# A change to a kernel

A Trainium2 kernel in Tile. Each change is traced through the code before it is run; then its result is given, and at the end why.

## The inputs

From the reference program:

~~~python
D_MODEL = 1024
BATCH = 1
SEQ = 2048
DEPTH = 1
GRID_W = 64
CTX_LEN = 256
N_HEADS_A = 8
HEAD_DIM_A = 128
WIDTH_A = N_HEADS_A * HEAD_DIM_A
QKV_CONV = 3
CHUNK = 64
WIDTH_B = 1024
N_GROUPS_B = 8
CONV_B = 3
N_DIR = 2
SPLIT_SIZES = (3 * WIDTH_A, WIDTH_A, 2 * N_DIR * N_HEADS_A, WIDTH_B, WIDTH_B, WIDTH_B, WIDTH_B, D_MODEL, D_MODEL)
IN_COLS = sum(SPLIT_SIZES)
DN_ALPHA = (2.0 * DEPTH) ** 0.25
DN_BETA = (8.0 * DEPTH) ** -0.25
LN_EPS = 1e-5
RMS_EPS = 1e-6
L2_EPS = 1e-6
kernel_name = "hybrid_gdn_shortconv_dit_block"
_first_inputs = setup_inputs
_drawn_inputs = setup_inputs
def setup_inputs(seed: int = 0) -> dict:
    key = jax.random.key(seed)
    ks = jax.random.split(key, 20)
    f32 = jnp.float32
    nrm = lambda k, shape, s: jax.random.normal(k, shape, f32) * s
    dt = jnp.exp(jax.random.uniform(ks[9], (DEPTH, N_DIR, N_HEADS_A), f32, np.log(1e-3), np.log(1e-1)))
    return {
        "x": nrm(ks[0], (BATCH, SEQ, D_MODEL), 1.0),
        "c": nrm(ks[1], (BATCH, D_MODEL), 1.0),
        "ctx": nrm(ks[2], (BATCH, CTX_LEN, D_MODEL), 1.0),
        "c_ctx": nrm(ks[3], (D_MODEL,), 1.0),
        "w_mod": nrm(ks[4], (DEPTH, D_MODEL, 3 * D_MODEL), 0.5 * D_MODEL ** -0.5),
        "b_mod": nrm(ks[5], (DEPTH, 3 * D_MODEL), 0.01),
        "w_in": nrm(ks[6], (DEPTH, D_MODEL, IN_COLS), D_MODEL ** -0.5),
        "b_in": nrm(ks[7], (DEPTH, IN_COLS), 0.01),
        "conv_qkv_w": nrm(ks[8], (DEPTH, QKV_CONV, 3 * WIDTH_A), QKV_CONV ** -0.5),
        "a_log": jnp.log(jax.random.uniform(ks[10], (DEPTH, N_DIR, N_HEADS_A), f32, 1.0, 16.0)),
        "dt_bias": dt + jnp.log(-jnp.expm1(-dt)),
        "o_norm_w": 1.0 + nrm(ks[11], (DEPTH, HEAD_DIM_A), 0.01),
        "conv_b_w": nrm(ks[12], (DEPTH, CONV_B, WIDTH_B), CONV_B ** -0.5),
        "conv_b_b": nrm(ks[13], (DEPTH, WIDTH_B), 0.01),
        "w_a": nrm(ks[14], (DEPTH, WIDTH_A, D_MODEL), DN_BETA * WIDTH_A ** -0.5),
        "w_b": nrm(ks[15], (DEPTH, WIDTH_B, D_MODEL), DN_BETA * WIDTH_B ** -0.5),
        "w_out": nrm(ks[16], (DEPTH, D_MODEL, D_MODEL), DN_BETA * D_MODEL ** -0.5),
        "ln_g": 1.0 + nrm(ks[17], (DEPTH, D_MODEL), 0.01),
        "ln_b": nrm(ks[18], (DEPTH, D_MODEL), 0.01),
    }
def setup_inputs(seed=0):
    import zlib
    import numpy as np
    out = dict(_first_inputs(seed))
    spreads = {}
    factors = {'ctx': 8.0,
     'c_ctx': 8.0,
     'b_mod': 8.0,
     'b_in': 8.0,
     'a_log': 8.0,
     'dt_bias': 5.424,
     'o_norm_w': 8.0,
     'conv_b_b': 8.0,
     'ln_g': 5.75,
     'ln_b': 5.802}
    for name, (base, spread) in spreads.items():
        noise = np.random.default_rng([zlib.crc32(name.encode()), seed]).standard_normal(out[name].shape)
        drawn = base * np.exp(spread * noise) if base else spread * noise
        out[name] = __import__('jax').numpy.asarray(drawn.astype(out[name].dtype))
    for name, factor in factors.items():
        out[name] = (out[name] * factor).astype(out[name].dtype)
    return out
def setup_inputs(seed=0):
    import zlib
    import numpy as np
    out = dict(_drawn_inputs(seed))
    spreads = {}
    factors = {'o_norm_w': 200.0,
     'conv_b_b': 200.0,
     'ln_g': 170.495,
     'ln_b': 180.538,
     'conv_b_w': 14.899,
     'w_b': 3.656}
    for name, (base, spread) in spreads.items():
        noise = np.random.default_rng([zlib.crc32(name.encode()), seed]).standard_normal(out[name].shape)
        drawn = base * np.exp(spread * noise) if base else spread * noise
        out[name] = __import__('jax').numpy.asarray(drawn.astype(out[name].dtype))
    for name, factor in factors.items():
        out[name] = (out[name] * factor).astype(out[name].dtype)
    return out
~~~

## The kernel

This version passes the check below. Parts that the changes do not touch are left out, as marked.

~~~python
from contextlib import ExitStack, contextmanager
import concourse.bass as bass
import concourse.tile as tile
from concourse import mybir
from concourse.masks import make_identity
F32 = mybir.dt.float32
FR = mybir.dt.float32r
AF = mybir.ActivationFunctionType
ALU = mybir.AluOpType
PSUM = bass.MemoryType.PSUM
DRAM = bass.MemoryType.DRAM
AXX = mybir.AxisListType.X
P = 128
D = 1024
KT = 8
H = 8
NX = 16
NCH = 18
L2_EPS = 1e-6
RMS_EPS = 1e-6
LN_EPS = 1e-5
DN_ALPHA = 2.0 ** 0.25
NEG = -1.0e30
FILL = lambda i: {-3: 24, -2: 84, -1: 56}[i] if i < 0 else 24 if i < 16 else 24 if i < 25 else 27
JOBS = [("b", t) for t in (1, 2, 0, 3)] + [("a", g) for g in range(4)]
ORDER, LATE = "1675243", "43"
GROUPS = [[6, 7, 8, 9], [4, 5, 10, 11], [2, 3, 12, 13], [0, 1, 14, 15]]
def bc(ap, n):
    return ap.to_broadcast([ap.shape[0], ap.shape[1], n])
class Kern:
    def __init__(self, tc):
        self.tc = tc
# ... lines 33 to 38 stand in the diff
        make_identity(nc, ident)
        self.ident = ident
        def blk(name, pat, sl, n, scale=None, **kw):
            t = pool.tile([P, n], F32, name=name)
            nc.vector.reduce_sum(t, sl(ident.rearrange(pat, **kw)), axis=mybir.AxisListType.XY if n == 1 else AXX)
            return t
        one = lambda name, b, lo, hi: blk(name, "p (a b) -> p a b", lambda v: v[:, :, lo:hi], 1, b=b)
        self.m16 = [one("m16l", 32, 0, 16), one("m16h", 32, 16, 32)]
        self.m32 = [one("m32l", 64, 0, 32), one("m32h", 64, 32, 64)]
        self.m64 = [one("m64l", 128, 0, 64), one("m64h", 128, 64, 128)]
        i16 = pool.tile([P, 16], F32, name="i16")
        nc.vector.reduce_sum(i16, ident.rearrange("p (a b) -> p b a", b=16), axis=AXX)
        self.i16 = i16
        io = tmp.tile([P, 16], F32, name="io16")
        nc.gpsimd.iota(io, pattern=[[1, 16]], base=0, channel_multiplier=0, allow_small_or_imprecise_dtypes=True)
        idx = tmp.tile([P, 1], F32, name="idx16")
        pr = tmp.tile([P, 16], F32, name="pr16")
        nc.vector.tensor_tensor(out=pr, in0=i16, in1=io, op=ALU.mult)
        nc.vector.reduce_sum(idx, pr, axis=AXX)
        self.tri16 = []
        for d, op in ((0, ALU.is_gt), (1, ALU.is_lt)):
            t = pool.tile([P, 16], F32, name=f"tri{d}")
            nc.vector.tensor_scalar(out=t, in0=io, scalar1=idx, scalar2=None, op0=op)
            self.tri16.append(t)
        self.mask = []
        for d in range(2):
            cm, st = (-1, 1) if d == 0 else (1, -1)
            mk = pool.tile([P, P], F32, name=f"mask{d}")
            nc.gpsimd.memset(mk, 0.0)
            nc.gpsimd.affine_select(out=mk, in_=mk, compare_op=ALU.is_ge, fill=NEG, base=0,
                                    pattern=[[st, P]], channel_multiplier=cm)
            self.mask.append(mk)
    def gdn_pools(self, es):
        tc = self.tc
        self.gb = self.pool(es, "gb", 2)
        self.g2 = es.enter_context(tc.tile_pool(name="g2", bufs=2, reuse_waits="tile"))
        self.g1 = es.enter_context(tc.tile_pool(name="g1", bufs=1, reuse_waits="tile"))
        self.pg = es.enter_context(tc.tile_pool(name="pg", bufs=2, space=PSUM, reuse_waits="tile"))
        self.pi = es.enter_context(tc.tile_pool(name="pi", bufs=2, space=PSUM, reuse_waits="tile"))
        self.pst = es.enter_context(tc.tile_pool(name="pst", bufs=2, space=PSUM, reuse_waits="tile"))
        self.S = [self.g1.tile([P, H, P], F32, name=f"S{d}") for d in range(2)]
# ... lines 80 to 86 stand in the diff
    def visit_load_q(self, v):
        if v["latent"]:
            v["qT"] = self.g1.tile([P, H, P], F32, name="qT")
            self.nc.sync.dma_start(v["qT"], v["src"]["qT"])
    def visit_load2(self, v):
        nc, g2, d, ci = self.nc, self.g2, v["d"], v["n"]
        src = v["src"]
        v["kt"] = kt = g2.tile([P, H, P], F32, name="kt")
        nc.sync.dma_start(kt, src["k"])
        v["vh"] = g2.tile([P, H, P], F32, name="vh")
        nc.sync.dma_start(v["vh"], src["v"])
        nc.gpsimd.tensor_tensor(out=kt, in0=kt, in1=bc(v["kd8"].unsqueeze(2), P), op=ALU.mult)
    def visit_decay(self, v):
        nc, g2, d, ci = self.nc, self.g2, v["d"], v["n"]
        gcT = self.gc[:, ci, d * 8:d * 8 + 8]
        cj = self.cc[:, ci, d * 8:d * 8 + 8]
        gcb = v["gcb"]
        gl = gcb[:, :, 127 if d == 0 else 0]
        t8 = g2.tile([P, 8], F32, name="t8", bufs=4)
        nc.vector.scalar_tensor_tensor(out=t8, in0=gcT, scalar=-1.0, in1=gl, op0=ALU.mult, op1=ALU.add)
        nc.vector.tensor_scalar(out=t8, in0=t8, scalar1=0.0, scalar2=None, op0=ALU.min)
        yield
        v["kd8"] = kd8 = g2.tile([P, 8], F32, name="kd8", bufs=4)
        nc.scalar.activation(out=kd8, in_=t8, func=AF.Exp)
        v["d8"] = d8 = g2.tile([P, 8], F32, name="d8", bufs=4)
        nc.scalar.activation(out=d8, in_=gl, func=AF.Exp)
        if v["latent"]:
            v["qd"] = qd = g2.tile([P, H, P], F32, name="qd", bufs=3)
            nc.scalar.activation(out=qd, in_=gcb, func=AF.Exp)
        yield
        nc.vector.tensor_tensor(out=kd8, in0=kd8, in1=cj, op=ALU.mult)
# ... lines 118 to 123 stand in the diff
        yield
        nc.vector.tensor_tensor(out=gcb, in0=gcb, in1=bc(cj.unsqueeze(2), P), op=ALU.mult)
    def gram_load(self, v, name):
        v[name] = self.g2.tile([P, H, P], F32, name=name, bufs=3)
        if v["again"]:
            self.nc.sync.dma_start(v[name], v["keep"][name])
    def gram(self, v, name, rhs):
        nc = self.nc
        N, kT, keep = v[name], v["kT"], v["keep"][name]
        if v["again"]:
            nc.vector.tensor_tensor(out=N, in0=N, in1=v["gcb"], op=ALU.mult)
            return
        for g in range(2):
            hs = slice(4 * g, 4 * g + 4)
            kk = self.pg.tile([P, 4, P], F32, name="gram")
            for h in range(4 * g, 4 * g + 4):
                nc.tensor.matmul(kk[:, h - 4 * g, :], kT[:, h, :], rhs[:, h, :], start=True, stop=True)
            if v["latent"]:
                kc = self.g1.tile([P, 4, P], F32, name="zat", bufs=2)
                nc.scalar.copy(out=kc, in_=kk)
                nc.scalar.dma_start(keep[:, hs], kc)
            nc.vector.tensor_tensor(out=N[:, hs], in0=kk, in1=v["gcb"][:, hs], op=ALU.mult)
    def inv_base(self, v):
        nc, g2, d, N = self.nc, self.g2, v["d"], v["N"]
        v["n32"] = n32 = g2.tile([P, H, 32], F32, name="n32")
        for g in range(4):
            s = slice(32 * g, 32 * g + 32)
            nc.scalar.mul(out=n32[s], in_=N[s, :, s], mul=-1.0)
        yield
        n16 = g2.tile([P, H, 16], F32, name="n16")
        rows = lambda t: t.unsqueeze(1).to_broadcast([P, H, 16])
        nc.scalar.mul(out=n16, in_=n32[:, :, 0:16], mul=self.m16[0])
        yield
        nc.vector.scalar_tensor_tensor(out=n16, in0=n32[:, :, 16:32], scalar=self.m16[1], in1=n16, op0=ALU.mult, op1=ALU.add)
        nc.vector.tensor_tensor(out=n16, in0=n16, in1=rows(self.tri16[d]), op=ALU.mult)
        R = g2.tile([P, H, 16], F32, name="R16")
        nc.gpsimd.tensor_copy(out=R, in_=rows(self.i16))
        order = list(range(0, 15) if d == 0 else range(15, 0, -1))
        left = lambda j: slice(j + 1, 16) if d == 0 else slice(0, j)
        def row(j):
            c = left(j)
            w = c.stop - c.start
            t = g2.tile([P, H * 15], F32, name="rb", bufs=3)[:, 0:H * w].rearrange("p (h c) -> p h c", c=w)
            nc.vector.stream_shuffle(t, n16[:, :, c], [j] * 16 + [16 + j] * 16)
            return t
        yield
        nxt = row(order[0])
        for i, j in enumerate(order):
            t, c = nxt, left(j)
            nc.vector.tensor_tensor(out=t, in0=t, in1=bc(R[:, :, j:j + 1], c.stop - c.start), op=ALU.mult)
            if i < 14:
                nxt = row(order[i + 1])
            nc.vector.tensor_tensor(out=R[:, :, c], in0=R[:, :, c], in1=t, op=ALU.add)
            yield
        v["r32"] = r32 = g2.tile([P, H, 32], F32, name="r32")
        for hf in range(2):
            nc.scalar.mul(out=r32[:, :, 16 * hf:16 * hf + 16], in_=R, mul=self.m16[hf])
        yield
        v["r32t"] = r32t = g2.tile([P, H, 32], F32, name="r32t")
        nc.vector.transpose(self.fl(r32t), self.fl(r32))
    @staticmethod
    def fl(t):
        return t.rearrange("p h c -> p (h c)")
    def inv_w16(self, v):
        nc = self.nc
        wp = self.pi.tile([P, H, 32], F32, name="pinv")
        for h in range(H):
            for g in range(4):
                s = slice(32 * g, 32 * g + 32)
                nc.tensor.matmul(wp[s, h, :], v["n32"][s, h, :], v["r32t"][s, h, :], start=True, stop=True)
        v["w16"] = self.g2.tile([P, H, 32], F32, name="w16", bufs=1)
        with self.tc.high_priority(100):
            nc.scalar.copy(out=v["w16"], in_=wp)
# ... lines 197 to 220 left out
    def inv_w32(self, v):
# ... lines 222 to 227 left out
        for _, p2 in self.blocks(v["d"], 32):
            with self.tc.high_priority(100):
                nc.scalar.copy(out=w32[p2], in_=wp[p2])
    def inv_d32(self, v):
# ... lines 232 to 242 left out
        for p1, _ in blks:
# ... lines 244 to 266 left out
    def st_ks(self, v):
# ... lines 268 to 271 left out
        for g in range(2):
            ps = self.pst.tile([P, 4, P], F32, name="pst")
            for h in range(4 * g, 4 * g + 4):
                nc.tensor.matmul(ps[:, h - 4 * g, :], v["kT"][:, h, :], S[:, h, :], start=True, stop=True)
# ... lines 276 to 278 left out
    def st_v(self, v, g):
# ... lines 280 to 283 left out
        v["v2", g] = v2 = self.g2.tile([P, 4, P], F32, name="v2")
        with self.tc.high_priority(100):
            nc.scalar.copy(out=v2, in_=ps)
    def st_o(self, v, g):
        nc, S, v2 = self.nc, self.S[v["d"]], v["v2", g]
        if v["latent"]:
            po = self.pst.tile([P, 4, P], F32, name="pst")
            for h in range(4 * g, 4 * g + 4):
                j = h - 4 * g
                nc.tensor.matmul(po[:, j, :], v["qd"][:, h, :], S[:, h, :], start=True, stop=False)
                nc.tensor.matmul(po[:, j, :], v["QK"][:, h, :], v2[:, j, :], start=False, stop=True)
            v["o_cb"][0](g, po)
    def st_u(self, v, g):
        nc, S, v2 = self.nc, self.S[v["d"]], v["v2", g]
        pu = self.pst.tile([P, 4, P], F32, name="pst")
        for h in range(4 * g, 4 * g + 4):
            nc.tensor.matmul(pu[:, h - 4 * g, :], v["kt"][:, h, :], v2[:, h - 4 * g, :], start=True, stop=True)
# ... lines 301 to 306 left out
    def load_w(self, w, m):
        parts = [self.wp.tile([P, KT, P], FR, name=n) for n in ("wh", "wl")]
        for t, src in zip(parts, self.w_d[w][m]):
            self.nc.sync.dma_start(t.bitcast(F32), src)
        return parts
# ... lines 312 to 321 left out
    def build(self, I, out):
        tc, nc, es = self.tc, self.nc, self.es
        self.I = I
        x2 = I["x"][0]
        self.w_in = I["w_in"][0]
        es.enter_context(tc.tile_pool(name="edge", bufs=1, side="right")).tile([P, 24], F32, name="edge")
# ... lines 328 to 338 left out
        self.w_d = {w: [[dt(f"{w}{p}d{m}", [P, KT, P]) for p in "hl"] for m in range(8)] for w in ("w_b", "w_a")}
        self.za_d = [dt(f"zad{i}", [4, P, H, P]) for i in range(4)]
        self.ga_d = [dt(f"gad{i}", [H, P, 512]) for i in range(4)]
        self.gb_d = [dt(f"gbd{i}", [H, P, 512]) for i in range(4)]
        self.mb_d = [dt(f"mbd{i}", [H, P, 512]) for i in range(4)]
        self.mg_d = [dt(f"mgd{i}", [H, P, 512]) for i in range(4)]
        self.ya_d = [dt(f"yad{i}", [H, P, 512]) for i in range(4)]
# ... lines 346 to 361 left out
        e1, eb, ef, e2, ew = (ExitStack() for _ in range(5))
# ... lines 363 to 377 left out
    def pool(self, es, name, bufs=1, **kw):
        return es.enter_context(self.tc.tile_pool(name=name, bufs=bufs, reuse_waits="tile", **kw))
    def projections(self, es, eb, cp):
        nc, I = self.nc, self.I
# ... lines 382 to 432 left out
        with self.tc.manual_schedule(engines={mybir.EngineType.PE}):
            for _ in steps:
# ... lines 435 to 438 left out
        at = None if t else [self.hb[1][2 * b:2 * b + 2] for b in range(4)]
        return [y for b in (0, 2) for y in self.tokens(self.st, [x[b], x[b + 1]], not t, at and at[b:b + 2])]
    def units(self, pair):
# ... lines 442 to 448 left out
        def phase(name, opening):
            def go():
                if "es" in ph:
                    ph["es"].close()
                ph["es"] = ExitStack()
                opening(ph["es"])
            return go
        def add(c0, evac, bias=None):
            out.append(dict(c0=c0, evac=evac, bias=bias))
# ... lines 458 to 473 left out
        def branch(m):
# ... lines 475 to 498 left out
            def evac_z(i, j, src):
# ... lines 500 to 504 left out
                for dst, part in zip(self.yb_d[tts(j)], (yh.bitcast(F32), zs)):
# ... lines 506 to 518 left out
        def open_g(e):
            ph["ev"] = self.pool(e, "eg", 2)
            if pair == 1:
                for i, part in enumerate(self.decays(self.pool(e, "gt"))):
                    part() if i == 0 else self.later(7 * i, part)
        first = len(out)
        for seg, dst in ((5, self.gb_d), (4, self.ga_d), (None, self.za_d)):
            for m in range(0, 8, 2):
                def evac(i, j, src, seg=seg, dst=dst, m=m):
                    b = (24 + m if seg is None else bcol(seg, m)) + i
                    zs = ph["ev"].tile([P, 512], F32, name="c11") if (i, j) == (0, 0) else src
                    if seg is None:
# ... lines 531 to 537 left out
                add(3072 + m * P if seg is None else cols(seg, m), evac)
# ... lines 539 to 557 left out
    def prep_b(self, k):
# ... lines 559 to 561 left out
        put = lambda c, src, eng=None: self.split(*self.B[c, k], src, eng)
        put("1", b11)
        put("3", b22, nc.vector)
        sub(b11, b12, b11)
        put("2", b21)
        sub(b12, b22, b12)
        put("5", b11, nc.vector)
        put("7", b12)
        sub(b12, b22, b11)
        put("6", b12, nc.vector)
        sub(b12, b12, b21)
        put("4", b12)
# ... lines 574 to 584 left out
    def renew(self):
        nc = self.nc
        tiles = {}
# ... lines 588 to 593 left out
        for i, c in enumerate(ORDER):
# ... lines 595 to 598 left out
            yield
    def parts_of_w(self):
# ... lines 601 to 603 left out
        def part(w, m):
# ... lines 605 to 608 left out
            for dst, src in zip(self.w_d[w][m], (hi, lo)):
                nc.sync.dma_start(dst, src.bitcast(F32))
        for i in range(16):
            self.later(4 + 14 * i, lambda i=i: part(("w_b", "w_a")[i // 8], i % 8))
    def gate_rows(self, pool):
# ... lines 614 to 616 left out
        for i in range(17):
# ... lines 618 to 634 left out
            yield
    def strassen(self, units):
# ... lines 637 to 639 left out
        def load(u):
            u["raw"] = []
            for kh in range(2):
                raw = ap.tile([P, 4, 256], F32, name=f"raw{kh}", bufs=2)
                nc.sync.dma_start(raw, self.w_in[512 * kh:512 * kh + 512, u["c0"]:u["c0"] + 256].rearrange("(k p) n -> p k n", p=P))
                u["raw"].append(raw)
# ... lines 646 to 666 left out
        def unit(u, nxt):
# ... lines 668 to 677 left out
            def combine(c, ps):
# ... lines 679 to 681 left out
                elif c == "6":
                    nc.vector.tensor_tensor(out=t["u2"], in0=ps, in1=t["u2"], op=ALU.add)
                elif c == "7":
                    t["u3"] = tile("u3")
                    nc.vector.tensor_tensor(out=t["u3"], in0=ps, in1=t["u2"], op=ALU.add)
                elif c == "5":
# ... lines 688 to 690 left out
                elif c == "2":
                    evac(0, 0, ps)
                elif c == "4":
# ... lines 694 to 698 left out
            for j, c in enumerate(ORDER):
# ... lines 700 to 711 left out
                if nxt or c not in "243":
                    post()
                else:
                    self.pending.append(post)
                if "renew" in u:
                    next(u["renew"])
                if nxt:
                    if j == 0:
                        sums(nxt)
                    split(nxt, c)
# ... lines 722 to 726 left out
        yield
        for n, cur in enumerate(units):
            nxt = units[n + 1] if n + 1 < len(units) else None
            if nxt:
                load(nxt)
            unit(cur, nxt)
# ... lines 733 to 736 left out
        self.pending.append(units[-1]["close"])
    def later(self, n, fn):
        self.due.append((self.tick + n, fn))
    def run_due(self):
# ... lines 741 to 743 left out
        for _, fn in now:
            fn()
    def modulation(self, cp, wmp):
        nc, I = self.nc, self.I
# ... lines 748 to 776 left out
        parts = (1, 3, 5)
# ... lines 778 to 784 left out
        pr = [pd.tile([4, 512], F32, name="pd") for _ in range(4)]
        mm = nc.tensor.matmul
        sl = [slice(m * 512, (m + 1) * 512) for m in range(4)]
        for k in range(KT):
            if k in parts:
                wh, wl = (wmp.tile([P, 2048], FR, name=n, bufs=2) for n in ("wmh", "wml"))
                for m in range(4):
                    self.split(wh[:, sl[m]], wl[:, sl[m]], wm[k][:, sl[m]], nc.vector if m % 2 else None)
            for m in range(4):
                if k in parts:
                    mm(pr[m], cr4[:, k, :], wh[:, sl[m]], start=False, stop=False)
                    mm(pr[m][0:2], cr4[:, k, 0:2], wl[:, sl[m]], start=False, stop=False)
                else:
                    mm(pr[m], cs4[:, k, :], wm[k][:, sl[m]], start=(k == 0), stop=(k == KT - 1))
# ... lines 799 to 809 left out
        for m in range(4):
            if m % 2:
                nc.vector.tensor_copy(out=mrow[:, sl[m]], in_=pr[m])
            else:
                nc.scalar.copy(out=mrow[:, sl[m]], in_=pr[m])
# ... lines 815 to 836 left out
    def tokens(self, pool, srcs, act=False, xs=None):
        nc, n = self.nc, len(srcs)
        xs = xs or [[pool.tile([P, D], F32, name="xt", bufs=None if pool is self.st else 2)] for _ in srcs]
# ... lines 840 to 949 left out
    def logits(self, pair):
# ... lines 951 to 956 left out
        for j, parts in enumerate(((("1", 0), ("2", 4)), (("1", 0), ("5", 0), ("3", 4)))):
            ps = self.pd.tile([P, 512], F32, name="pd")
            seq = [(a, b) for c, k0 in parts for k in range(4)
# ... lines 960 to 964 left out
    def decays(self, g1):
        abT = self.abT
        nc, I = self.nc, self.I
        tl = lambda n: g1.tile([P, NCH, 16], F32, name=n)
        tt = nc.vector.tensor_tensor
        ts = lambda o, i, a, op, b=None, op1=None: (nc.vector.tensor_scalar(out=o, in0=i, scalar1=a, scalar2=b, op0=op, op1=op1)
                                                    if op1 is not None else
                                                    nc.vector.tensor_scalar(out=o, in0=i, scalar1=a, scalar2=None, op0=op))
        stt = nc.vector.scalar_tensor_tensor
        rate = g1.tile([P, 16], F32, name="rate")
        dtb = g1.tile([P, 16], F32, name="dtb")
        rows = lambda t: t.unsqueeze(1).to_broadcast([P, NCH, 16])
        xg, y, z, p = tl("xg"), tl("gy"), tl("gz"), tl("gp")
        def logs():
# ... lines 979 to 981 left out
            tt(out=xg, in0=abT[:, :, 0:16], in1=rows(dtb), op=ALU.add)
            stt(out=y, in0=xg, scalar=-1.0, in1=xg, op0=ALU.mult, op1=ALU.max)
            nc.scalar.activation(out=y, in_=y, func=AF.Exp, scale=-1.0)
            ts(z, y, 2.0, ALU.add)
            nc.vector.reciprocal(z, z)
            tt(out=z, in0=z, in1=y, op=ALU.mult)
            tt(out=y, in0=z, in1=z, op=ALU.mult)
            ts(p, y, 1.0 / 17.0, ALU.mult)
            for k in (15, 13, 11, 9, 7, 5, 3):
                stt(out=p, in0=p, scalar=1.0 / k, in1=y, op0=ALU.add, op1=ALU.mult)
            stt(out=p, in0=p, scalar=1.0, in1=z, op0=ALU.add, op1=ALU.mult)
            ts(xg, xg, 0.0, ALU.max)
            stt(out=p, in0=p, scalar=2.0, in1=xg, op0=ALU.mult, op1=ALU.add)
            stt(out=p, in0=p, scalar=-1.0, in1=rows(rate), op0=ALU.mult, op1=ALU.mult)
            nc.scalar.activation(out=y, in_=abT[:, :, 16:32], func=AF.Exp, scale=-1.0)
            ts(y, y, 1.0, ALU.add)
            nc.vector.reciprocal(y, y)
            rk = g1.tile([P, NCH, 8], F32, name="rk")
            ts(rk, self.ssk, L2_EPS, ALU.add)
            nc.vector.reciprocal(rk, rk)
            for d in range(2):
                tt(out=self.cc[:, :, 8 * d:8 * d + 8], in0=y[:, :, 8 * d:8 * d + 8], in1=rk, op=ALU.mult)
        def sums():
            gv = p.rearrange("p c (d h) -> p d c h", d=2)
            cs = self.pt.tile([P, 2, NCH, 8], F32, name="pt")
            for d in range(2):
                tr = g1.tile([P, P], F32, name=f"tri{d}")
                nc.gpsimd.memset(tr, 1.0)
                nc.gpsimd.affine_select(out=tr, in_=tr, compare_op=ALU.is_ge, fill=0.0, base=0,
                                        pattern=[[1 - 2 * d, P]], channel_multiplier=2 * d - 1)
                nc.tensor.matmul(cs[:, d], tr, gv[:, d], start=True, stop=True)
            nc.vector.tensor_copy(out=self.gc.rearrange("p c (d h) -> p d c h", d=2), in_=cs)
            nc.scalar.activation(out=self.ngam, in_=self.gc, func=AF.Exp)
            ts(self.ngam, self.ngam, -1.0, ALU.mult)
        def turn():
            flat = self.gc.rearrange("p c h -> p (c h)")
            for i in range(3):
                tp = self.pt.tile([96, P], F32, name="pt")
                nc.tensor.transpose(tp, flat[:, 96 * i:96 * i + 96], self.ident)
                row = g1.tile([96, P], F32, name="gcrow", bufs=2)
                nc.vector.tensor_copy(out=row, in_=tp)
                nc.sync.dma_start(self.gc_d[6 * i:6 * i + 6, :].rearrange("c (h t) -> (c h) t", t=P), row)
        return [logs, sums, turn]
    def window(self, es, settle):
        tc, nc, I = self.tc, self.nc, self.I
        fa = es.enter_context(tc.tile_pool(name="fa", bufs=1, side="right", reuse_waits="tile"))
        fe = es.enter_context(tc.tile_pool(name="fe", bufs=2, side="right", reuse_waits="tile"))
        self.gk = self.pool(self.ek, "gk", side="right")
        cur = {k: (fa.tile([P, 512], FR, name=f"ah{k}"), fa.tile([P, 512], FR, name=f"al{k}")) for k in range(KT)}
        got = {}
        def fetch(job, k):
            if job[0] == "b":
                for t, src in zip(cur[k], self.yb_d[job[1]]):
                    nc.sync.dma_start(t.bitcast(F32), src[k])
            else:
                got[k] = fe.tile([P, 512], F32, name="yr", bufs=8)
                nc.sync.dma_start(got[k], self.ya_d[job[1]][k])
        def feed(job, k, eng=None):
            if job[0] == "b":
                fetch(job, k)
            else:
                self.split(*cur[k], got.pop(k), eng)
        def ahead(job, m):
            gt = fe.tile([P, 512], F32, name="gt")
            if job[0] == "b":
                nc.sync.dma_start(gt, self.gb_d[job[1]][m])
                return gt, None
            mt = fe.tile([P, 512], F32, name="mt")
            for i, c in enumerate(GROUPS[job[1]][::2]):
                sl = slice((c % 4) * P, (c % 4) * P + 256)
                nc.sync.dma_start(gt[:, 256 * i:256 * i + 256], self.ga_d[c // 4][m][:, sl])
                nc.sync.dma_start(mt[:, 256 * i:256 * i + 256], self.mb_d[c // 4][m][:, sl])
            return gt, mt
        def evac(job, m, ps, gt, mt):
# ... lines 1056 to 1062 stand in the diff
        self.job_at, self.tail = 0, False
        for k in range(KT):
            fetch(jobs[0], k)
        w0 = self.load_w("w_b", 0)
        while self.pending:
            self.pending.pop(0)()
        settle()
        pd = self.pf
        def fillers():
            mm = nc.tensor.matmul
            fed, w = True, [w0]
            for jn, job in enumerate(jobs):
                nxt = jobs[jn + 1] if jn + 1 < len(jobs) else None
                self.job_at = jn
                if self.tail:
                    yield
                while not ready(job):
                    yield True
                W = "w_b" if job[0] == "b" else "w_a"
                if not fed:
                    w = [self.load_w(W, 0)]
                    for k in range(KT):
                        fetch(job, k)
                    if not self.tail:
                        yield True
                    if job[0] == "a":
                        for k in range(KT):
                            feed(job, k, nc.vector if self.tail and k % 2 else None)
                fed = False
                for m in range(8):
                    ps = pd.tile([P, 512], F32, name="pf")
                    wh, wl = w.pop(0)
# ... lines 1095 to 1103 stand in the diff
                    for k in range(KT):
                        ah, al = cur[k]
                        mm(ps, wh[:, k, :], ah, start=(k == 0), stop=False)
                        yield
                        mm(ps, wh[:, k, :], al, start=False, stop=False)
                        yield
                        mm(ps, wl[:, k, :], ah, start=False, stop=(k == KT - 1))
                        if m == 7 and fed:
                            feed(nxt, k, nc.vector if self.tail and k % 2 else None)
                        if k < KT - 1:
                            yield
                    evac(job, m, ps, *end)
                    yield
        def src(d, n):
            tt, b = n // 4, n % 4
            s = dict(kT=self.kT_d[tt][b], k=self.k_d[tt][b], v=self.v_d[tt][b],
                     gc=self.gc_d[n, d * 1024:(d + 1) * 1024].partition_broadcast(P))
            if tt < 4:
                s["qT"] = self.qT_d[tt][b]
            return s
        order = [[16, 17] + list(range(16)), [17, 16] + list(range(15, -1, -1))]
        late = []
        def o_cb(n, again):
            op = {}
            def ahead():
                for g in range(2 if again else 0):
                    op[g] = self.g1.tile([P, 4, P], F32, name="op", bufs=2)
                    nc.sync.dma_start(op[g], self.o_d[n][:, 4 * g:4 * g + 4])
            def cb(g, po):
                hs = slice(4 * g, 4 * g + 4)
                ot = self.g1.tile([P, 4, P], F32, name="ot", bufs=4)
                if not again:
                    nc.scalar.copy(out=ot, in_=po)
                    nc.scalar.dma_start(self.o_d[n][:, hs], ot)
                else:
                    nc.vector.tensor_tensor(out=ot, in0=po, in1=op[g], op=ALU.add)
                    late.append((n, hs, ot))
            return cb, ahead
        vs, seen = [], set()
        for s in range(18):
            for d in range(2):
                n = order[d][s]
                vs.append(dict(d=d, n=n, latent=n < 16, first=s == 0, src=src(d, n), o_cb=o_cb(n, n < 16 and n in seen),
                               again=n < 16 and n in seen,
                               keep=dict(N=self.kk_d[n], QK=self.kq_d[n]) if n < 16 else dict(N=None, QK=None)))
                seen.add(n)
        nv = len(vs)
        fil = fillers()
        def dense(n):
            for _ in range(n):
                if next(fil, None):
                    return
        ET = mybir.EngineType
        with tc.manual_schedule(engines={ET.PE, ET.DVE, ET.Activation, ET.Pool, ET.SP}):
            norms, sol, turned = iter(()), iter(()), []
            def go(it, n=1):
                for _ in range(n):
                    next(it, None)
# ... lines 1162 to 1183 stand in the diff
                    self.visit_load2(v1)
                    self.inv_w16(v1)
                if v2 and v2["latent"]:
# ... lines 1187 to 1197 stand in the diff
                    self.st_v(v0, 1)
                go(sol)
                if v1:
                    self.inv_x16(v1)
                go(dec)
# ... lines 1203 to 1208 stand in the diff
                go(sol, 2)
                if v0:
                    self.st_u(v0, 0)
                if v1:
                    self.inv_w32(v1)
                go(dec)
# ... lines 1215 to 1220 stand in the diff
                    turned.append((n, parts))
                go(norms)
                go(sol, 2)
                if i >= -1:
# ... lines 1225 to 1235 stand in the diff
                    self.inv_w64(v1)
                go(norms)
                go(sol, 9)
                go(dec)
                if i < -1:
                    dense(FILL(i) - FILL(i) // 2)
                if v3:
                    self.gram(v3, "N", v3["kT"])
# ... lines 1244 to 1258 stand in the diff
        shp = list(x.shape)
        y = pool.tile(shp, F32, name="nry", bufs=2)
        t = pool.tile(shp, F32, name="nrt", bufs=1)
        I32 = mybir.dt.int32
        nc.vector.tensor_scalar(out=y.bitcast(I32), in0=x.bitcast(I32), scalar1=-0.5, scalar2=float(0x5F3759DF), op0=ALU.mult, op1=ALU.add)
        for _ in range(3):
            nc.vector.scalar_tensor_tensor(out=t, in0=y, scalar=-0.5, in1=y, op0=ALU.mult, op1=ALU.mult)
            nc.vector.tensor_tensor(out=t, in0=t, in1=x, op=ALU.mult)
            nc.vector.scalar_tensor_tensor(out=y, in0=t, scalar=1.5, in1=y, op0=ALU.add, op1=ALU.mult)
        return y
    def norm(self, n, parts):
# ... lines 1270 to 1275 stand in the diff
                nc.scalar.activation(out=jk, in_=o[:, j, :], func=AF.Square, accum_out=ms[:, hs.start + j:hs.start + j + 1])
            yield
        e8 = g2.tile([P, H], F32, name="e8")
        nc.vector.tensor_scalar(out=e8, in0=self.ssq[:, n, :], scalar1=L2_EPS, scalar2=RMS_EPS * P, op0=ALU.add, op1=ALU.mult)
        nc.vector.scalar_tensor_tensor(out=ms, in0=ms, scalar=1.0 / P, in1=e8, op0=ALU.mult, op1=ALU.add)
        ms = self.rsqrt(g2, ms)
        yield
        for hs, o in parts:
            for j in range(4):
                nc.scalar.mul(out=o[:, j, :], in_=o[:, j, :], mul=ms[:, hs.start + j:hs.start + j + 1])
            yield
    def norm_out(self, n, parts):
# ... lines 1288 to 1301 stand in the diff
        wo = I["w_out"][0]
        vec, gp, mm = nc.vector, nc.gpsimd, nc.tensor.matmul
        po = self.pool(es, "po", 6, space=PSUM)
        bo = self.pool(es, "bo")
        self.B = B = {}
        for c in ORDER:
            for k in range(4):
                B[c, k] = bo.tile([P, 512], FR, name=f"oh{c}{k}"), bo.tile([P, 512], FR, name=f"ol{c}{k}")
        bank = lambda: po.tile([P, 512], F32, name="po")
        def go(n):
            for _ in range(n):
                next(fil, None)
        eo = ExitStack()
        gate = self.pool(eo, "og").tile([P, D], F32, name="gate")
        st = self.pool(eo, "ow", 5)
        er = ExitStack()
        rp = self.pool(er, "or")
        rows = rp.tile([3, D], F32, name="rows")
        ones = rp.tile([3, P], F32, name="ones")
        nc.vector.memset(ones, 1.0)
        nc.sync.dma_start(rows[0:2], self.gate_d)
        nc.sync.dma_start(rows[2:3], I["b_mod"][:, 2048:3072])
        go(24)
        for hf in range(2):
            cs = slice(512 * hf, 512 * hf + 512)
            pg = bank()
            mm(pg, ones, rows[:, cs], start=True, stop=True)
            nc.scalar.mul(out=gate[:, cs], in_=pg, mul=0.5)
        er.close()
        def operands():
            b = {}
            def load(k, i):
                j, kk = ((0, k), (1, k), (1, k + 4), (0, k + 4))[i]
                b[k, i] = st.tile([P, 512], F32, name="ow")
                nc.scalar.dma_start(b[k, i], wo[kk * P:kk * P + P, 512 * j:512 * j + 512])
            sub = lambda o, x, y: vec.tensor_tensor(out=o, in0=x, in1=y, op=ALU.subtract)
            for i in range(4):
                load(0, i)
            yield
            for k in range(4):
                b11, b12, b22, b21 = b4 = [b.pop((k, i)) for i in range(4)]
                put = lambda c, src, eng=None: self.split(*B[c, k], src, eng)
                for i, t in enumerate(b4):
                    cs = slice(512, D) if i in (1, 2) else slice(0, 512)
                    (gp if i % 2 else vec).tensor_tensor(out=t, in0=t, in1=gate[:, cs], op=ALU.mult)
                    yield
                if k < 3:
                    for i in range(5 - 4):
                        load(k + 1, i)
                put("1", b11)
                yield
                put("3", b22, vec)
                yield
                sub(b11, b12, b11)
                put("2", b21)
                yield
                sub(b12, b22, b12)
                put("5", b11, vec)
                yield
                put("7", b12)
                yield
                sub(b12, b22, b11)
                put("6", b12, vec)
                yield
                sub(b12, b12, b21)
                put("4", b12)
                yield
                if k < 3:
                    for i in range(5 - 4, 4):
                        load(k + 1, i)
        for _ in operands():
            go(9)
        eo.close()
        units = [(gi, p) for gi in range(4) for p in range(2)]
        pools = [self.pool(es, "o0")]
        A, raw, src = {}, {}, {}
        def load(u):
            gi, p = units[u]
            raw[u] = [pools[u % 2].tile([P, 4, 256], F32, name=f"raw{kh}") for kh in range(2)]
            for kh in range(2):
                nc.sync.dma_start(raw[u][kh], self.mg_d[gi][4 * kh:4 * kh + 4, :, 256 * p:256 * p + 256].rearrange("k p n -> p k n"))
# ... lines 1383 to 1387 left out
        def sums(u, eng):
# ... lines 1389 to 1392 left out
            for e, o, a, b, op in ((eng, s1, a21, a22, ALU.add), (vec, s2, s1, a11, ALU.subtract),
                                   (eng, s3, a11, a21, ALU.subtract), (vec, s4, a12, s2, ALU.subtract)):
                if u or o is not s2:
# ... lines 1396 to 1403 left out
        for _ in fil:
            pass
        ew.close()
        pools.append(self.pool(es, "o1"))
# ... lines 1408 to 1416 left out
        for u, (gi, p) in enumerate(units):
            more = u + 1 < len(units)
            n = GROUPS[gi][2 * p] * P
# ... lines 1420 to 1430 left out
            def put(i, j):
                o = part(t, i, j)
                vec.bn_stats(ls[:, i, j], o)
                left[i] -= 1
                if left[i]:
                    return
                mv = op.tile([P, 2], F32, name="lnmv")
                vec.bn_aggr(mv, ls[:, i].rearrange("p a b -> p (a b)"))
                nc.scalar.activation(out=mv[:, 1:2], in_=mv[:, 1:2], func=AF.Sqrt, bias=self.eps_ln)
                vec.reciprocal(mv[:, 1:2], mv[:, 1:2])
                for j in range(2):
                    cs = slice(512 * j, 512 * j + 512)
                    o = part(t, i, j)
                    stt(out=o, in0=o, scalar=mv[:, 0:1], in1=lng[:, cs], op0=ALU.subtract, op1=ALU.mult)
                    stt(out=o, in0=o, scalar=mv[:, 1:2], in1=lnb[:, cs], op0=ALU.mult, op1=ALU.add)
                    nc.sync.dma_start(out2[n + i * P:n + i * P + P, cs], o)
            kept = {}
            for j, c in enumerate(ORDER):
# ... lines 1449 to 1459 left out
                elif c == "6":
                    tt(out=u2, in0=ps, in1=u2, op=ALU.add)
                elif c == "7":
                    tt(out=u3, in0=ps, in1=u2, op=ALU.add)
                elif c == "5":
                    tt(out=z, in0=ps, in1=u3, op=ALU.add)
                    add_x(1, 1, z)
                    put(1, 1)
                    add_x(0, 1, u2)
                    add_x(1, 0, u3)
                elif c == "2":
                    add_x(0, 0, ps)
                    put(0, 0)
                elif c == "4":
                    tt(out=u3, in0=u3, in1=ps, op=ALU.subtract)
                    put(1, 0)
                else:
                    tt(out=u2, in0=ps, in1=u2, op=ALU.add)
                    put(0, 1)
# ... lines 1479 to 1482 left out
_INS = ["x", "c", "ctx", "c_ctx", "w_mod", "b_mod", "w_in", "b_in", "conv_qkv_w", "a_log", "dt_bias", "o_norm_w",
        "conv_b_w", "conv_b_b", "w_a", "w_b", "w_out", "ln_g", "ln_b"]
# ... lines 1485 to 1500 left out
~~~

## The check

Each version is built for the chip and then run in the instruction-level simulator with its race detector on. The run must end, and the outputs must be finite and agree with the reference within bounds. A version can fail by a data race, a semaphore race, a deadlock, NaN or inf, wrong values, a read of memory that it has not written, or a refusal by the build. The simulator fills memory that was never written with NaN and refuses most reads of bytes that still belong to an earlier tile. Tile gives a tile its slot at its first write; tiles of one tag take their slots in the order in which the code first writes them, while other ready work may be reordered; a deadlock over slots is found when the kernel is built.

## Change 1, to the kernel above

~~~diff
--- before.py
+++ after.py
@@ -33,6 +33,7 @@
         self.nc = tc.nc
         self.es = ExitStack()
         self.due, self.tick, self.phase_of, self.pending, self.tail = [], 0, {}, [], False
+        self.hold, self.early = [], True
     def consts(self, pool, tmp):
         nc = self.nc
         ident = pool.tile([P, P], F32, name="ident")
@@ -80,7 +81,7 @@
     def visit_load(self, v):
         nc, g2 = self.nc, self.g2
         src = v["src"]
-        v["kT"] = self.gk.tile([P, H, P], F32, name="kT", bufs=3)
+        v["kT"] = self.gk.tile([P, H, P], F32, name="kT", bufs=4)
         nc.sync.dma_start(v["kT"], src["kT"])
         v["gcb"] = self.gb.tile([P, H, P], F32, name="gcb")
         nc.sync.dma_start(v["gcb"].rearrange("p h t -> p (h t)"), src["gc"])
@@ -118,6 +119,7 @@
         for h in range(H):
             nc.vector.scalar_tensor_tensor(out=gcb[:, h, :], in0=gcb[:, h, :], scalar=gcT[:, h:h + 1], in1=self.mask[d],
                                            op0=ALU.subtract, op1=ALU.min)
+        yield
         nc.scalar.activation(out=gcb, in_=gcb, func=AF.Exp)
         if v["latent"]:
             nc.gpsimd.tensor_tensor(out=qd, in0=qd, in1=v["qT"], op=ALU.mult)
@@ -1056,7 +1058,8 @@
             nc.vector.scalar_tensor_tensor(out=gt, in0=gt, scalar=1.0, in1=ps, op0=ALU.add, op1=ALU.mult)
             if job[0] == "a":
                 (nc.vector if self.tail else nc.gpsimd).tensor_tensor(out=gt, in0=gt, in1=mt, op=ALU.add)
-            nc.sync.dma_start((self.mb_d if job[0] == "b" else self.mg_d)[job[1]][m], gt)
+            put = lambda: nc.sync.dma_start((self.mb_d if job[0] == "b" else self.mg_d)[job[1]][m], gt)
+            put() if self.tail or self.early else self.hold.append(put)
         jobs = JOBS
         done = set()
         ready = lambda j: j[0] == "b" or done.issuperset(GROUPS[j[1]])
@@ -1095,9 +1098,10 @@
                     end = ahead(job, m)
                     if m < 7:
                         w.append(self.load_w(W, m + 1))
-                    elif nxt is not None and ready(nxt):
+                    elif fed:
+                        w.append(self.load_w("w_b" if nxt[0] == "b" else "w_a", 0))
+                    if m == 6 and nxt is not None and ready(nxt):
                         fed = True
-                        w.append(self.load_w("w_b" if nxt[0] == "b" else "w_a", 0))
                         if nxt[0] == "a":
                             for k in range(KT):
                                 fetch(nxt, k)
@@ -1162,22 +1166,27 @@
             def turn():
                 for n, parts in turned:
                     self.norm_out(n, parts)
-                    done.add(n)
+                    self.hold.append(lambda n=n: done.add(n))
                 turned.clear()
+            shelf = []
+            def ship(all=False):
+                for fn in shelf + (self.hold if all else []):
+                    fn()
+                shelf[:] = [] if all else self.hold
+                self.hold.clear()
+            self.visit_load(vs[0])
             for i in range(-3, nv):
                 get = lambda k: vs[i + k] if 0 <= i + k < nv else None
-                v0, v1, v2, v3 = get(0), get(1), get(2), get(3)
+                v0, v1, v2, v3, v4 = (get(k) for k in range(5))
                 dec = self.visit_decay(v3) if v3 else iter(())
+                self.early = i < -1
                 if i < -1:
                     dense(FILL(i) // 2)
                 if v0:
                     self.st_ks(v0)
                     v0["o_cb"][1]()
                 if v3:
-                    self.visit_load(v3)
                     self.gram_load(v3, "N")
-                if v2 and v2["latent"]:
-                    self.gram_load(v2, "QK")
                 go(sol, 2)
                 go(norms)
                 if v1:
@@ -1187,11 +1196,14 @@
                     self.gram(v2, "QK", v2["qT"])
                 if i == -1 or v2 and v2["again"] or not v2:
                     dense(8)
-                if v3:
-                    self.visit_load_q(v3)
+                ship()
                 go(sol, 2)
                 if v1:
                     self.inv_d16(v1)
+                if v3:
+                    self.visit_load_q(v3)
+                if v4:
+                    self.visit_load(v4)
                 go(sol)
                 if v0:
                     self.st_v(v0, 0)
@@ -1203,6 +1215,7 @@
                 turn()
                 if i >= -1:
                     dense(4)
+                ship()
                 go(sol, 2)
                 if v0:
                     self.st_o(v0, 0)
@@ -1215,6 +1228,9 @@
                 go(sol, 2)
                 if v0:
                     self.st_o(v0, 1)
+                if v3 and v3["latent"]:
+                    self.gram_load(v3, "QK")
+                ship()
                 if late:
                     n, parts = late[0][0], [late.pop(0)[1:], late.pop(0)[1:]]
                     norms = self.norm(n, parts)
@@ -1225,11 +1241,13 @@
                     dense(4)
                 if v0:
                     self.st_u(v0, 1)
+                go(dec)
                 if v1:
                     self.inv_d32(v1)
+                ship()
+                go(norms)
+                go(sol, 2)
                 go(dec)
-                go(norms)
-                go(sol, 9)
                 if i >= -1:
                     dense(8)
                 if v1:
@@ -1244,15 +1262,18 @@
                     sol = self.inv_base(v3)
                 if i == -1 or v3 and v3["again"] or not v3:
                     dense(8)
+                ship()
                 if v1:
                     self.inv_d64(v1)
                 go(sol, 2)
                 go(norms)
                 if i == -1 or not v3 or not v3["again"]:
                     dense(8)
-                go(sol)
+            ship()
+            ship(True)
             go(norms, 9)
             turn()
+            ship(True)
             return fil
     def rsqrt(self, pool, x):
         nc = self.nc
@@ -1270,6 +1291,9 @@
         nc = self.nc
         g1, g2 = self.g1, self.g2
         ms = g2.tile([P, H], F32, name="ms")
+        self.za = [g1.tile([P, 4, P], F32, name="zat", bufs=2) for _ in parts]
+        for (hs, _), za in zip(parts, self.za):
+            nc.sync.dma_start(za, self.za_d[n // 4][n % 4][:, hs, :])
         for hs, o in parts:
             for j in range(4):
                 jk = g1.tile([P, P], mybir.dt.bfloat16, name="jk")
@@ -1288,14 +1312,12 @@
         nc, g1 = self.nc, self.g1
         gi, = [g for g in range(4) if n in GROUPS[g]]
         sl = slice(GROUPS[gi].index(n) * P, GROUPS[gi].index(n) * P + P)
-        for hs, o in parts:
-            za = g1.tile([P, 4, P], F32, name="zat", bufs=2)
-            nc.sync.dma_start(za, self.za_d[n // 4][n % 4][:, hs, :])
+        for (hs, o), za in zip(parts, self.za):
             tp = self.pg.tile([P, 4, P], F32, name="gram")
             for j in range(4):
                 nc.tensor.transpose(tp[:, j, :], o[:, j, :], self.ident)
             nc.vector.scalar_tensor_tensor(out=za, in0=tp, scalar=self.cvT[:, 104:105], in1=za, op0=ALU.mult, op1=ALU.mult)
-            nc.sync.dma_start(self.ya_d[gi][hs, :, sl].rearrange("h p t -> p h t"), za)
+            self.hold.append(lambda hs=hs, za=za: nc.sync.dma_start(self.ya_d[gi][hs, :, sl].rearrange("h p t -> p h t"), za))
     def final(self, es, ew, x2, out2, fil):
         nc, I = self.nc, self.I
         self.tail = True
~~~

### Trace

1. Hunks in order.
- `__init__`: adds `self.hold` and `self.early`.
- `visit_load`: `kT` goes from 3 to 4 buffers (pool `gk`, 4 KiB each).
- `visit_decay`: one more `yield` before the `gcb` Exp.
- `evac`: the `gt` store is either immediate or appended to `hold`.
- `fillers`: `fed` and the `yr` fetches move to m == 6; the next job's weights stay at m == 7.
- Loop: `ship`, `shelf`, delayed `done.add`, `vs[0]` loaded before the loop, `visit_load(v4)`, later `visit_load_q(v3)`, `gram_load(v3, "QK")` after `st_o(v0, 1)`, one more `go(dec)`, fewer `go(sol)`.
- `norm`/`norm_out`: `zat` loads move to the first norm segment; the `ya_d` stores are held.

2. `kT`. Visit k is loaded at i = k-4 and takes the slot of k-4. That tile is read last in `st_ks(v0)`, issued at the top of the same iteration. Live afterwards: v1, v2, v3, v4, which is 4 slots. `vs[0]` is loaded before the loop, `vs[1]` at i=-3, and `vs[35]` at i=31; `get(4)` is None from i=32. Each is loaded before its `visit_decay` runs.

3. `gcb`, 2 slots. Visit k overwrites k-2, which is v2 when v4 loads. Its last reader is `gram(v2, "QK", ...)`, written above `visit_load(v4)`. `inv_base`, still running for v2, reads `N` and not `gcb`. At i=-2, `vs[2]` takes `vs[0]`'s slot; `vs[0]` is not latent and ended with its N gram. This closes.

4. `visit_decay` now has 5 segments. `go(dec)` stands after `inv_x16`, after `inv_w32`, before `inv_d32`, after the new `go(sol, 2)`, and after `go(sol, 9)`: 5 calls, all before `gram(v3, "N")`. Segment 4 reads `qT`, loaded well before it. `qT` has one slot, and `gram(v2, "QK", v2["qT"])` precedes the new load.

5. `inv_base`: 3 yields, 15 in the loop, 1 after `r32`, so 20 segments. Calls before `sol` is replaced: 2 at the iteration's end, then 2+2+1+1+2+2+2+2+2+9, total 27. `r32t` is therefore written before the next iteration's `inv_w16`.

6. `QK`, 3 slots: the new load takes v0's, freed by `st_o(v0, 1)` just above. Could it read `keep` before it is written? The tightest pair is index 19 (n=8, first) and 20 (n=8, again). At i=17, `gram(v2=19, "QK")` issues the scalar-queue store, and `gram_load(v3=20, "QK")` comes later in the same body. The DMA page of the Trainium skill says queue order does not order two DMAs and a semaphore wait is needed; the tracked write-then-read of the same DRAM tile supplies it.

7. `zat`, 2 slots. Index 20's norm starts at i=20; the last `kc` in this tag is from i=17. For a norm begun at i, the five `go(norms)` calls (after `turned.append`, before the new `go(sol, 2)`, after `inv_w64`, end, next top) finish both multiplies. At i+1 `turn()` runs `norm_out` and holds two stores plus `done`. The ship after `dense(4)` shelves them, and the ship after `gram_load(v3, "QK")` issues them. Only then does the next norm set `self.za` and load. So each SP load waits on a store placed earlier. In the shelf both stores precede `done.add`, so `ready` never admits an unwritten `ya_d`.

8. `gt`, 2 slots, is the delicate one. An evac at filler step s is followed by the load needing its slot at step s+25. Could that load be queued on SP before the held store, a cycle? Ships per iteration from i=-1: S1 after the first dense, S2, S3, S4 before the inner `dense(8)`, S5 near the end. A store needs two ships. For i=18..32 the gaps are S4-16-S5-8-S1, so an evac on the first step is issued by s+23. For i=-1 and i=17 the sum is also 24. For i=0..16 it is 16.

9. From i=33 `not v3` adds `dense(8)`, making S4-16-S5-16-S1 = 32 steps, so the bound alone does not close it. Real positions: i=-3 gives 40 steps, i=-2 gives 92, i=-1 gives 40, i=0..17 give 24 each (total 604), then 32 each: 764 after i=22. Four b jobs need 4*192 = 768, reached at i=23 in the first dense. Job a0 needs n=6 (index 23), done at i=24 S3. The next dense loads operands and returns on `yield True`; 16 steps follow, so T=16 after i=24 and T=272 after i=32.

10. Group 1 is done at i=28, before a0's m == 6 check at T=145 (i=29); group 2 at i=32, before T=337. The stream stays continuous. At i=33: S4 at 288, S5 at 304. At i=34: S1 at 320, S2 at 324, S4 at 328, S5 at 344. At i=35: S1 at 360, S2 at 364, S4 at 368, S5 at 384, end 392.
- The evac at 288 is issued at S5=304, load at 313.
- 312 is issued at 324, load 337.
- 336 is shelved at 344 and issued at S1=360, load 361: clear by one step.
- 360 is issued at 364; 384 at the final ship, 392.

No load precedes its store.

11. Early and late ends: at i=-3 and -2 `early` is True, so stores are immediate. The b3 m=7 `mb_d` store goes out at i=23 S2, before a2, the first job to read it, does. After the loop `ship()`, `ship(True)`, `turn()`, `ship(True)` leave nothing held. In `final`, `tail` makes stores direct.

12. `fillers`: at m == 6 the weights for m=7 are appended, at m == 7 the next job's; the pop order holds. The 8 `yr` slots were emptied by `got.pop` before the fetch. If `ready` fails at m == 6, `fed` stays False and the unfed branch loads all. `nxt` None leaves `fed` False.

13. Space grows by 4 KiB per partition in `gk`. The total cannot be formed, because pools in left-out lines share SBUF. No new operand form appears; `norm_out` still reads one PSUM tensor on the vector engine.

14. Weighing: the riskiest new access is the held `gt` store against the reload of its slot, closed by S1 at step 360 before the load at 361. The `zat` reuse is closed by the ship before `if late`. What remains is the unseen SBUF total and a miscount of one step. The forecast is a pass.

Verdict before the run: it passes the check (chance of passing: 82 in 100).

### Result

The version passed the check. It also gave the right result on a Trainium2 chip.

## Why change 1 passed

A near version deadlocked:

~~~text
DeadlockException: Deadlock detected!
Tile gt_15908 (needed by I-15909, InstDMACopy from kernel.py::1049) is waiting for a slot of tag 'gt' (without tag= or offset=, a tile's tag is its name) of pool 'fe' (bufs=2); all of that tag's slots are held by gt_15802, gt_15857.
If the tiles on a line above must be live at the same time, raise bufs= for their tag or give some of them another tag.
  line 1517, in kernel: with _tile.TileContext(nc) as tc:
~~~

From that version to this one:

~~~diff
--- before.py
+++ after.py
@@ -34,5 +34,5 @@
         self.es = ExitStack()
         self.due, self.tick, self.phase_of, self.pending, self.tail = [], 0, {}, [], False
-        self.hold = []
+        self.hold, self.early = [], True
     def consts(self, pool, tmp):
         nc = self.nc
@@ -1060,5 +1060,5 @@
                 (nc.vector if self.tail else nc.gpsimd).tensor_tensor(out=gt, in0=gt, in1=mt, op=ALU.add)
             put = lambda: nc.sync.dma_start((self.mb_d if job[0] == "b" else self.mg_d)[job[1]][m], gt)
-            put() if self.tail else self.hold.append(put)
+            put() if self.tail or self.early else self.hold.append(put)
         jobs = JOBS
         done = set()
@@ -1167,5 +1167,5 @@
                 for n, parts in turned:
                     self.norm_out(n, parts)
-                    done.add(n)
+                    self.hold.append(lambda n=n: done.add(n))
                 turned.clear()
             shelf = []
@@ -1180,4 +1180,5 @@
                 v0, v1, v2, v3, v4 = (get(k) for k in range(5))
                 dec = self.visit_decay(v3) if v3 else iter(())
+                self.early = i < -1
                 if i < -1:
                     dense(FILL(i) // 2)
@@ -1230,4 +1231,5 @@
                 if v3 and v3["latent"]:
                     self.gram_load(v3, "QK")
+                ship()
                 if late:
                     n, parts = late[0][0], [late.pop(0)[1:], late.pop(0)[1:]]
~~~

The riskiest point is the `gt` ring, two slots. With a held store, `evac` on filler step s frees its slot only after two `ship()` calls, while `ahead` reloads that slot at step s+25. Were the reload queued on SP first, it would wait for a store behind it. That rule comes from the code and the message.

From i = -1 on, the ships are close enough. The tightest case is step 336: shelved at 344, shipped at 360, reload at 361. At i = -3 and -2 they are not. The first `evac` is step 24; the ship at step 32 only shelves it. Then come `dense(8)` and `dense(42)`, so the next ship is at step 82, yet the third `gt` load is at step 49. `self.early = i < -1` with `put() if self.tail or self.early` stores at once there.

The near version held those stores too. Its message fits: one `gt` tile waits while two earlier ones hold both slots, at a DMA copy. Likely these are the first three column blocks of the first "b" job; the message does not name the job. The deferred `done.add` and the extra `ship()` do not shorten that early window. The deadlock arose in the build, so it gave no program.

The trace in hindsight. Steps 8 to 11 decided it: 8 to 10 bound the held stores from i = -1 on, and step 11 notes that "at i=-3 and -2 `early` is True, so stores are immediate". The recount agrees: 40, 92, 40, then 24 each to 604, 764 after i = 22, 272 after i = 32, and 360 against 361. Step 11 did not work out that without `early` the step-24 store would ship only at 82, against a load at 49. Step 13 left the SBUF total open because lines are left out; the result settles that it fits.

To carry over. When a store that frees a ring slot is deferred to flush points in a manually scheduled queue, count the steps from production through the needed flushes against the next load of that slot, in the prologue and the tail as well as the steady loop.
